# A change to a kernel

A Trainium2 kernel in raw Bass. Each change is traced through the code before it is run; then its result is given, and at the end why.

## The inputs

From the reference program:

~~~python
D_MODEL = 1024
BATCH = 1
SEQ = 256
DEPTH = 1
DEC_BATCH = 8
DEC_SEQ = 16
PAST_LEN = 256
CHUNK = 64
S5_WIDTH = 512
S5_GROUP = 16
S5_GROUPS = S5_WIDTH // S5_GROUP
S5_STATE = 64
RET_HEADS = 4
RET_DK = 128
RET_DV = 256
RET_QK = RET_HEADS * RET_DK
RET_V = RET_HEADS * RET_DV
ROPE_BASE = 10000.0
MOE_GROUPS = 4
MOE_EXPERTS = 8
MOE_TOPK = 2
MOE_FF = 256
EPS = 1e-6
IN_SPLITS = (S5_WIDTH, RET_QK, RET_QK, RET_V, RET_V, D_MODEL, D_MODEL)
IN_WIDTH = S5_WIDTH + 2 * RET_QK + 2 * RET_V + 2 * D_MODEL
kernel_name = 'hybrid_s5_retention_hmoe_stream_step'
~~~

The reference program's inputs, by name, type and shape:

~~~text
x_prompt: float32 [1, 256, 1024]
x_sample: float32 [8, 16, 1024]
state_s5_re: float32 [1, 8, 32, 64]
state_s5_im: float32 [1, 8, 32, 64]
state_ret: float32 [1, 8, 4, 128, 256]
c_prompt: float32 [1, 1024]
c_sample: float32 [8, 1024]
w_ada: float32 [1, 1024, 6144]
b_ada: float32 [1, 6144]
norm1: float32 [1, 1024]
norm2: float32 [1, 1024]
w_in: float32 [1, 1024, 5632]
s5_a_re: float32 [1, 32, 64]
s5_a_im: float32 [1, 32, 64]
s5_log_dt: float32 [1, 32]
s5_b_re: float32 [1, 32, 64, 16]
s5_b_im: float32 [1, 32, 64, 16]
s5_c_re: float32 [1, 32, 16, 64]
s5_c_im: float32 [1, 32, 16, 64]
s5_d: float32 [1, 512]
s5_w_glu: float32 [1, 512, 512]
s5_b_glu: float32 [1, 512]
w_s5_out: float32 [1, 512, 1024]
w_ret_out: float32 [1, 1024, 1024]
w_out: float32 [1, 1024, 1024]
w_rg: float32 [1, 1024, 4]
b_rg: float32 [1, 4]
w_re: float32 [1, 4, 1024, 8]
b_re: float32 [1, 4, 8]
w1: float32 [1, 4, 8, 1024, 256]
w3: float32 [1, 4, 8, 1024, 256]
w2: float32 [1, 4, 8, 256, 1024]
final_norm: float32 [1024]
~~~

## The kernel

This version passes the check below. Parts that the changes do not touch are left out, as marked.

~~~python
import numpy as np
import concourse.bass as bass
from concourse import mybir
from contextlib import ExitStack
D = 1024
SEQ = 256
STREAMS = 8
FRAMES = 16
T = 3
NTOK = T * 128
KD = D // 128
S5W = 512
NST = 16
HEADS = 4
DK = 128
DV = 256
GROUPS = 4
EXPERTS = 8
NEXP = GROUPS * EXPERTS
FF = 256
EPS = 1e-6
# ... lines 22 to 24 left out
CAP = 64
PAIRS = NEXP // 2
# ... lines 27 to 34 stand in the diff
R_N = 872
def shape_constants():
# ... lines 37 to 65 left out
    r[:, R_ZM:R_ZM + 32] = (own * np.exp(lg[None, :, None] * (FRAMES - 1.0 - p % FRAMES)[:, None, None])).reshape(128, 32)
    n = np.arange(SEQ)
# ... lines 68 to 76 stand in the diff
        rec[:, k, :, 1] = rec[:, k, :, 0] + NTOK * k
    return {"c_keep": c, "c_spread": spread.reshape(128, -1), "c_ret": r, "c_mask": mask, "c_starts": starts,
            "c_rec": rec.reshape(128, -1)}
def build(nc, A):
    f32, i32, f32r = mybir.dt.float32, mybir.dt.int32, mybir.dt.float32r
    ALU, ACT, AX = mybir.AluOpType, mybir.ActivationFunctionType, mybir.AxisListType
    MUL, ADD, SUB = ALU.mult, ALU.add, ALU.subtract
    ctx = ExitStack()
    with ctx:
        def sem(name):
            return ctx.enter_context(nc.semaphore(name))
# ... lines 88 to 90 left out
        mem = [ctx.enter_context(nc.sbuf_tensor("weights", [128, WEIGHTS], f32)),
               ctx.enter_context(nc.sbuf_tensor("working", [128, WORDS - WEIGHTS], f32))]
# ... lines 93 to 97 left out
        def at(off, *shape, dt=None):
            n = int(np.prod(shape))
            assert off + n <= WEIGHTS or WEIGHTS <= off and off + n <= WORDS, (off, shape)
            v = mem[0][:, off:off + n] if off < WEIGHTS else mem[1][:, off - WEIGHTS:off - WEIGHTS + n]
            if dt is not None:
                v = v.bitcast(dt)
            return shaped(v, *shape)
# ... lines 105 to 118 left out
        PANEL, RING = 4096, 5
        UP, DOWN = KD * 2 * FF, 2 * D
# ... lines 121 to 127 stand in the diff
        adab = keep(512)
        stat = keep(64)
        rec = keep(2, T, META)
        wr = keep(KD, 36)
        B0 = (keep.next + 7) // 8 * 8
        W0 = B0 + 12288
        nT = at(B0, KD, NTOK)
        qk = at(B0 + 3072, 2, T, 512)
# ... lines 136 to 165 stand in the diff
        qT = ret(HEADS, NTOK)
        kT = ret(HEADS, NTOK)
# ... lines 168 to 238 left out
        ps = [ctx.enter_context(nc.psum_tensor(f"bank{i}", [128, 512], f32)) for i in range(8)]
# ... lines 240 to 242 left out
        free = [sem(f"bank{i}_free") for i in range(8)]
        act_own, dve_own, pool_own = sem("act_own"), sem("dve_own"), sem("pool_own")
# ... lines 245 to 252 stand in the diff
                 "xgT_ready h_done silu_ready hs_ready hTp_done hT_ready y_done y_copied gate_copied gidx_copied sidx_copied x3_ready y_summed y3_ssq y3_ms "
                 "y3_rstd yout_ready hf_out kv_out s0_out0 s0_out1 s0_out2 n2_out  y_out").split()
        S = {n: sem(n) for n in names}
        tally = {}
        class Own:
            def __init__(self, eng, own):
                self.eng, self.own = eng, own
            def __call__(self, ins, ready=None, frees=None):
                if frees is not None:
                    b, n = turns[frees]
                    ins.then_inc(free[b], 1)
# ... lines 264 to 268 left out
                ins.then_inc(s, 1)
# ... lines 270 to 273 left out
        def turn(name, bank=None):
            if bank is None:
                bank = (0, 1, 2, 3, 7)[rotating[0] % 5]
                rotating[0] += 1
            if uses[bank]:
                nc.tensor.wait_ge(free[bank], uses[bank])
            uses[bank] += 1
            turns[name] = (bank, uses[bank])
            return ps[bank]
        def filled(ins, name):
            ins.then_inc(full[turns[name][0]], 1)
        def multiplied(eng, name):
            b, n = turns[name]
            eng.wait_ge(full[b], n)
            return ps[b]
        def copied(eng, name):
            b, n = turns[name]
            eng.wait_ge(free[b], n)
# ... lines 292 to 295 left out
        split_keys = [("in", p) for p in range(1, 7)] + panels[panels.index(("in", 7)):]
# ... lines 297 to 324 left out
        ident = const[:, C_ID:C_ID + 128]
        @block.tensor
        def _(pe):
            mm = nc.tensor.matmul
            def transposes(name, pieces, bank=None):
                o = turn(name, bank)
                for off, n, m, piece in pieces:
                    ins = nc.tensor.transpose(o[0:n, off:off + m], piece, ident[0:m, 0:m])
                filled(ins, name)
            def ada(m):
                o = turn(("ada", m))
                for k in range(KD):
# ... lines 337 to 340 left out
                    for j in range(4):
                        ins = mm(o[32 * j:32 * j + 32, :], condT[:, k, :],
                                 panel(key, 2, 2048)[:, k % 2, 512 * j:512 * j + 512], start=k == 0, stop=k == KD - 1)
                filled(ins, ("ada", m))
            def adaT(m):
                copied(pe, ("ada", m))
                transposes(("adaT", m), [(128 * c, 128, 128, modrow[:, m, 128 * c:128 * c + 128]) for c in range(4)])
# ... lines 348 to 356 stand in the diff
                        pe.wait_ge(S[ready], k // 2 + 1)
                    for n, (x, w) in enumerate(((high, whi), (high, wlo), (low, whi))):
                        ins = mm(o[:, :], x[:, k, 128 * t:128 * t + 128], w[:, k, lo:lo + 512],
# ... lines 360 to 362 left out
            def chan_gemm(name, key, c, rhs, kt, of=None):
                wv = panel(key, kt, 512)
                o = turn(name)
                for k in range(kt):
                    if of:
                        copied(pe, (of, k))
                    ins = mm(o[:, 0:NTOK], wv[:, k, 128 * c:128 * c + 128], rhs[:, k, :], start=k == 0, stop=k == kt - 1)
                filled(ins, name)
                last_turn[key] = name
# ... lines 372 to 377 stand in the diff
            for k in range(3, 6):
                x_transposes(k)
            pe.wait_ge(S["silu_c"], 1)
            ada(0)
            adaT(0)
# ... lines 383 to 423 stand in the diff
            pe.wait_ge(S["rope_done"], 4)
            for r, n in ((0, "qT"), (1, "kT")):
# ... lines 426 to 434 left out
            def head(h):
                lo = DV * h
# ... lines 437 to 441 left out
                for b2 in range(4):
                    o = turn(("kvs", h, b2))
                    for r in range(2):
                        ins = mm(o[:, DV * r:DV * r + DV], kz[:, 2 * b2 + r, :], vv[:, 2, lo:lo + DV], start=True, stop=True)
# ... lines 446 to 570 left out
            def down(t, u):
# ... lines 572 to 576 left out
                for hf in range(2):
                    for k in range(2):
                        for e in range(2):
                            o_ = 1024 * k + 512 * hf
                            ins = mm(ps[5 + hf][64 * e:64 * e + 64, :], hT[:, u, k, 64 * e:64 * e + 64],
# ... lines 582 to 608 left out
            with pe.If(passes > 1):
                with pe.Fori(PAIRS // 2, passes * (PAIRS // 2)) as t:
                    for u in range(2):
                        rows_by_channel(t, u)
                        up(t, u)
                        hidden_by_channel(t, u)
# ... lines 615 to 622 stand in the diff
                if key == ("in", 8):
                    sp.wait_ge(S["s0_in1"], 16 * 3)
                for j in last_users(i):
                    multiplied(sp, last_turn[panels[j]])
                if key == ("in", 7):
                    sp.wait_ge(S["high_moved"], 1)
                n = 2048 if key[0] == "glu" else PANEL
# ... lines 630 to 639 stand in the diff
            def free_place(lo, hi):
                for j in last_users(len(panels), (lo, hi)):
                    multiplied(sp, last_turn[panels[j]])
            for u in range(2):
                free_place(u * 2 * UP, (u + 1) * 2 * UP)
                sp.dma_start(wup[:, u], A["p_up"][u, :, :, :]).then_inc(S[f"up_in{u}"], 16)
                if u == 0:
                    sp.wait_ge(S["hf_out"], 16)
                free_place(4 * UP + u * 2 * DOWN, 4 * UP + (u + 1) * 2 * DOWN)
                sp.dma_start(wdown[:, u], A["p_down"][u, :, :, :]).then_inc(S[f"down_in{u}"], 16)
            def load(t, m, u):
                sp.wait_ge(S["h_done"], 2 * t + u - 1)
                sp.dma_start(wup[:, u], A["p_up"][2 * m + u, :, :, :]).then_inc(S[f"up_in{u}"], 16)
                sp.wait_ge(S["y_done"], 2 * t + u - 1)
                sp.dma_start(wdown[:, u], A["p_down"][2 * m + u, :, :, :]).then_inc(S[f"down_in{u}"], 16)
            multiplied(sp, ("g2", 1, 1))
            sp.wait_ge(S["n2_ssq"], T)
            sp.dma_start(wup2[:, 1], A["p_up"][2, :, 1, :]).then_inc(S["spare_in"], 16)
            sp.wait_ge(S["n2_out"], 16 * T)
            sp.dma_start(wup2[:, 0], A["p_up"][2, :, 0, :]).then_inc(S["spare_in"], 16)
            sp.wait_ge(S["h_done"], 1)
# ... lines 661 to 665 left out
            sp.dma_start(wdown[:, 0], A["p_down"][4, :, :, :]).then_inc(S["down_in0"], 16)
# ... lines 667 to 670 left out
            sp.wait_ge(S["np_ready"], 1)
# ... lines 672 to 676 left out
            sp.wait_ge(S["rows_out"], 1)
            for t in range(T):
                sp.dma_start(ys[:, t], y_d.rearrange("(k t p) d -> t p k d", k=2, t=T)[t]).then_inc(S[f"ys_in{t}"], 16)
        @block.scalar
        def _(act):
            run = Own(act, act_own)
            A_ = nc.scalar.activation
            cp = nc.scalar.copy
            act.dma_start(vecs[:, 0:V_N], A["vecs"]).then_inc(S["vecs_in"], 16)
# ... lines 686 to 703 stand in the diff
                for n, (half, vec, j) in enumerate(pieces):
                    run(cp(scsh[:, vec, 4 * j:4 * j + 4, :], o[:, :, 2 * half + j, 0:NCOND]),
                        frees=("adaT", m) if n == len(pieces) - 1 else None)
# ... lines 707 to 714 left out
            def leading_parts(key):
                panel_arrived(act, key)
                high_place_free(act, key)
                run(cp(panel_high(key, PANEL, 1), panel(key, PANEL, 1)), "w_high")
# ... lines 719 to 754 stand in the diff
                    run(cp(qk[:, p - 1, t, :], o[:, :]), frees=("in", p, t))
                elif p <= 4:
                    run(cp(vv[:, t, 512 * (p - 3):512 * (p - 3) + 512], o[:, :]), frees=("in", p, t))
                else:
# ... lines 759 to 770 stand in the diff
            for n, dst in (("qT", qT), ("kT", kT)):
# ... lines 772 to 774 left out
            act.wait_ge(S["oT_ready"], 4)
# ... lines 776 to 881 left out
            for t in range(T):
                act.wait_ge(S["yout_ready"], t + 1)
                act.dma_start(A["o_y"][t, :, :], yout[:, t, :]).then_inc(S["y_out"], 16)
# ... lines 885 to 887 left out
        def _(dve):
            run = Own(dve, dve_own)
            tt, ts, stt = nc.vector.tensor_tensor, nc.vector.tensor_scalar, nc.vector.scalar_tensor_tensor
            tred = nc.vector.tensor_reduce
            def bc(v, axis, n):
                v = v.unsqueeze(axis)
# ... lines 894 to 901 stand in the diff
            run(tt(d_(1), are, d_(0), MUL), "expin_ready")
# ... lines 903 to 910 left out
            run(stt(d_(3), d_(7), -c2, d_(3), MUL, ADD))
# ... lines 912 to 920 stand in the diff
            run(tt(d_(8), d_(2), d_(6), MUL))
# ... lines 922 to 931 left out
            run(tt(d_(12), d_(9), are, MUL))
# ... lines 933 to 938 stand in the diff
                    dve.wait_ge(S["adab_in"], 16)
# ... lines 940 to 945 left out
            def modulate(name, sc, sh):
                for k in range(KD):
# ... lines 948 to 952 left out
                    run(tt(smp, smp, bc(scsh[:, sh, k, 1:NCOND], 2, FRAMES), ADD), frees=(name, k))
# ... lines 954 to 972 stand in the diff
            def split_panel(n):
# ... lines 974 to 976 left out
                split(panel(key, PANEL, 1), panel_high(key, PANEL, 1), panel_low(key, PANEL, 1), "w_split")
# ... lines 978 to 1024 stand in the diff
            for r in range(2):
# ... lines 1026 to 1250 left out
        def _(pool):
            run = Own(pool, pool_own)
            tt = nc.gpsimd.tensor_tensor
            def bc(v, axis, n):
                v = v.unsqueeze(axis)
# ... lines 1256 to 1316 stand in the diff
                pool.dma_start(s0[n % 3], A["s0"][n // 2, :, 4 * (n % 2):4 * (n % 2) + 4, :]).then_inc(S[f"s0_in{n % 3}"], 16)
            states_in(0)
# ... lines 1319 to 1321 left out
            pool.wait_ge(S["rope_done"], 4)
# ... lines 1323 to 1325 left out
            pool.dma_start(adab, A["b_ada"][2, :, :]).then_inc(S["adab_later_in"], 16)
            for h in range(HEADS):
                copied(pool, ("kvp", h))
                if h + 2 < HEADS:
                    copied(pool, ("s", h))
                    pool.dma_start(msk[:, h % 2, :], A["c_mask"][h + 2, :, :]).then_inc(S[f"mask_in{h % 2}"], 16)
                pool.dma_start(A["o_retp"][h, :, :], kvo).then_inc(S["kv_out"], 16)
                for n in (2 * h, 2 * h + 1):
                    copied(pool, ("kvs", h, 2 * (n % 2) + 1))
                    pool.dma_start(A["o_rets"][h, :, 4 * (n % 2):4 * (n % 2) + 4, :], s0[n % 3]).then_inc(S[f"s0_out{n % 3}"], 16)
# ... lines 1336 to 1415 left out
def kernel(**inputs):
# ... lines 1417 to 1421 left out
    G, P, J = 32, 64, 16
# ... lines 1423 to 1441 left out
    by_chan = lambda a: a.reshape(-1, 128).T
    v = np.zeros((128, V_N), np.float32)
    v[:, V_DT:V_DT + NST] = by_state(np.repeat(g["s5_log_dt"][l][:, None], P, 1))
    v[:, V_ARE:V_ARE + NST] = by_state(g["s5_a_re"][l])
# ... lines 1446 to 1464 stand in the diff
    arrays["h0"] = C(h0.reshape(128, -1))
# ... lines 1466 to 1476 left out
    A = {}
    for name, a in arrays.items():
        A[name] = nc.dram_tensor(f"in_{name}", a.shape, mybir.dt.from_np(a.dtype), kind="ExternalInput").ap()
    outs = {"o_y": (T, 128, D), "o_s5": (128, 2 * NST * NCOND), "o_retp": (HEADS, DK, DV), "o_rets": (HEADS, DK, STREAMS, DV)}
    for name, shape in outs.items():
        A[name] = nc.dram_tensor(f"out_{name}", shape, mybir.dt.float32, kind="ExternalOutput").ap()
# ... lines 1483 to 1490 left out
~~~

## The check

Each version is built for the chip and then run in the instruction-level simulator with its race detector on. The run must end, and the outputs must be finite and agree with the reference within bounds. A version can fail by a data race, a semaphore race, a deadlock, NaN or inf, wrong values, a read of memory that it has not written, or a refusal by the build. The simulator fills memory that was never written with NaN and refuses most reads of bytes that still belong to an earlier tile.

## Change 1, to the kernel above

~~~diff
--- before.py
+++ after.py
@@ -27,8 +27,11 @@
 MAXPASS = NTOK // CAP
 META = 3
 NO_ROW = 4096
-V_DT, V_ARE, V_AIM, V_N1, V_N2, V_D, V_BG, V_BR = 0, 16, 32, 48, 56, 64, 68, 72
-V_N = 73
+LC = 4
+NCH = NTOK // LC
+NPC = SEQ // LC
+V_DT, V_ARE, V_AIM, V_N1, V_N2, V_D, V_BG, V_BR = 0, 16, 32, 48, 56, 64, 80, 84
+V_N = 85
 C_ID, C_UP, C_ONE, C_IOTA, C_PAR, C_PAIR, C_REV, C_PT, C_HALF = 0, 128, 256, 384, 512, 544, 576, 608, 613
 C_N = 616
 R_ROPE, R_XI, R_KD, R_ZM = 0, 768, 832, 840
@@ -68,9 +71,9 @@
     full = np.exp(lg[:, None, None] * np.abs(n[:, None] - n[None, :])) * (n[:, None] // CHUNK <= n[None, :] // CHUNK)
     same = np.exp(lg[:, None, None] * np.abs(p[:, None] - p[None, :])) * (p[:, None] // FRAMES == p[None, :] // FRAMES)
     mask = np.concatenate([full[:, 0:128, :], full[:, 128:256, 128:256], same], 2).astype(f)
-    starts = np.ones((128, NTOK), f)
+    starts = np.ones((128, NCH), f)
     starts[:, 0] = 0.0
-    starts[:, SEQ::FRAMES] = 0.0
+    starts[:, NPC::FRAMES // LC] = 0.0
     rec = np.zeros((128, 2, T, META), f)
     for k in range(2):
         rec[:, k, :, 0] = p[:, None] + 128 * np.arange(T) - NO_ROW
@@ -121,7 +124,7 @@
         assert WEIGHTS == 4 * (UP + DOWN)
         keep = Region(WEIGHTS, WORDS)
         const = keep(C_N)
-        vecs = keep(76)
+        vecs = keep(88)
         condT = keep(KD, 32)
         modrow = keep(3, 512)
         scsh = keep(4, KD, NCOND)
@@ -136,30 +139,40 @@
         vv = at(B0 + 6144, T, 1024)
         gg = at(B0 + 9216, T, 1024)
         gates = at(B0 + 3072, T, 2048)
-        x_in = at(B0 + 6144, T, D)
-        bbraw = at(B0 + 9216, 2, NST, 32)
-        bbar = at(B0 + 10240, 2, NST, 32)
-        btmp = at(B0 + 11264, 2, NST, 32)
-        sqj = at(B0 + 11264, 1024)
+        x_in = at(B0 + 3072, T, D)
+        sqj = at(B0, 1024)
+        condraw = at(B0 + 1024, KD, 32)
+        bt_most = at(B0 + 6144, 6, 512)
+        rot = at(B0 + 9216, 2, NST, NCH)
         early = Region(RING * PANEL, WEIGHTS)
         zT = early(4, NTOK)
-        pw = early(2, NST, 40)
-        ptmp = early(2, NST, 8)
-        starts = early(NTOK)
+        bd = at(RING * PANEL, 2, NST, 32)
+        ctraw = at(RING * PANEL + 1024, 2, NST, 16)
+        h0 = early(2, NST, STREAMS)
+        h0s = early(2, NST, STREAMS)
         hfin = early(2, NST, NCOND)
+        starts = early(NCH)
+        decay = early(4, NCH)
+        bt_last = early(2, 512)
+        disc = modrow[:, 1, 0:14 * NST].rearrange("p (n s) -> p n s", n=14)
+        al = modrow[:, 1, 224:384].rearrange("p (r s l) -> p r s l", r=2, s=NST)
+        fm = modrow[:, 1, 384:512].rearrange("p (r s m) -> p r s m", r=2, s=NST)
         rc = at(WORDS - R_N, R_N)
         work = Region(W0, WORDS - R_N)
-        uT = work(4, NTOK)
-        rot = work(2, 2, 2, NTOK)
-        rtmp = work(2, NTOK)
-        m4 = work(4, NTOK)
-        condraw = at(work.next - 4 * NTOK, KD, 32)
-        hri = work(2, 2, NTOK)
-        decay = work(2, NTOK)
-        btp = work(2, 4, 128)
-        ct = work(2, NST, 32)
-        h0 = work(2, NST, STREAMS)
-        disc = work(14, NST)
+        U = work(NST, NCH)
+        uT = at(W0, 4, NTOK)
+        m4 = work(4, 4 * NCH)
+        hb = work(2, 2, 4, NCH + 1)
+        bst = at(W0, 2, NST, LC, 32)
+        bbraw = at(W0 + 4096, 2, NST, 16)
+        ctmp = at(W0 + 1536, 2, NST, 5, 16)
+        pq = work(2, NST, 5, 32)
+        toep = work(NST, 128)
+        rtmp = at(work.next - NST * 128, 2, NST, 32)
+        bprod = at(4 * PANEL, 4, NST, LC, 16)
+        def bt(i, r):
+            v = bt_most[:, i // 2] if i < 12 else bt_last[:, i // 2 - 6]
+            return v[:, 128 * (2 * (i % 2) + r):128 * (2 * (i % 2) + r) + 128]
         oT = uT
         W1 = W0 + 1536
         ret = Region(W1, WORDS - R_N)
@@ -245,8 +258,8 @@
         panel_in = [sem(f"panel_in{i}") for i in range(RING)]
         names = ("const_in cond_in vecs_in x_in starts_in bb_in ct_in h0_in adab_in adab_later_in wr_in rec_in ret_in mask_in0 mask_in1 "
                  "s0_in0 s0_in1 s0_in2 spread_in x2_in fn_in ys_in0 ys_in1 ys_in2 "
-                 "silu_c x_ssq x_ms x_rstd xn_ready scales1 scales3 prompt_xT prompt_x2T disc_exp expin_ready ang_ready disc_sin rotation_ready zeros_ready "
-                 "bbar_ready bt_copied decay_ready rot_ready h_ready y_read h_copied z_ready oT_ready rope_done "
+                 "silu_c x_ssq x_ms x_rstd xn_ready scales1 scales3 prompt_xT prompt_x2T disc_exp expin_ready ang_ready disc_sin rotation_ready bst_zero pq_zero "
+                 "bst_ready bd_ready bt_copied pq_ready diag_ready toep_copied u_copied decay_ready rot_ready scanned h_ready y_read z_ready oT_ready rope_done "
                  "qx_zero qx_ready kd_ready kz_ready o_ssq o_ms o_rstd og_ready merged x2_ready "
                  "n2_ssq n2_ms n2_rstd xn2_ready e_in_ready e_out_ready sel_ready records_ready later_records cval_ready cval2_ready "
                  "np_ready xg_zero w_split w_split_rest w_high n1_high n1_split high_moved oT_split ogT_split mT_split up_in0 up_in1 spare_in down_in0 down_in1 gathered0 gathered1 scattered0 scattered1 rows_out tr_done "
@@ -348,9 +361,10 @@
             def split_gemm(name, key, t, high, low, kt, width=512, lo=0, ready=None):
                 whi, wlo = panel_high(key, kt, width), panel_low(key, kt, width)
                 n = split_keys.index(key)
-                pe.wait_ge(S["w_split"], n + 1)
-                if 1 <= n <= 5:
-                    pe.wait_ge(S["w_split_rest"], n)
+                if n:
+                    pe.wait_ge(S["w_split"], n)
+                if n <= 5:
+                    pe.wait_ge(S["w_split_rest"], n + 1)
                 o = turn(name)
                 for k in range(kt):
                     if ready and k % 2 == 0:
@@ -372,6 +386,10 @@
             def x_transposes(k, bank=None):
                 transposes(("xT", k), [(128 * t, 128, 128, x_in[:, t, 128 * k:128 * k + 128]) for t in range(T)], bank)
             pe.wait_ge(S["const_in"], 16)
+            pe.wait_ge(S["bst_ready"], 4)
+            for g in range(8):
+                transposes(("BT", g), [(128 * n, 128, 128, bst[:, n % 2, 2 * g + n // 2].rearrange("p m c -> p (m c)"))
+                                       for n in range(4)])
             pe.wait_ge(S["xn_ready"], T)
             for k in range(3):
                 x_transposes(k, 4 + k)
@@ -383,41 +401,59 @@
             for k in range(6, KD):
                 x_transposes(k)
             panel_arrived(pe, ("in", 0))
-            for c in range(4):
+            def chunk_inputs(a):
+                pe.wait_ge(S["u_copied"], 16 * (a + 1))
+                pe.wait_ge(S["bt_copied"], 8)
+                for r in range(2):
+                    o = turn(("bu", a, r), 5 + r)
+                    for q in range(4):
+                        ins = mm(o[:, NCH * q:NCH * q + NCH], bt(4 * a + q, r), U[:, 4 * a + q, :], start=True, stop=True)
+                    filled(ins, ("bu", a, r))
+            def within_chunks(a):
+                if a == 0:
+                    pe.wait_ge(S["pq_ready"], 4)
+                    pe.wait_ge(S["bd_ready"], 1)
+                    pe.wait_ge(S["diag_ready"], 1)
+                o = turn(("T", a))
+                mm(o[:, :], ident, toep[:, 4 * a:4 * a + 4, :].rearrange("p q c -> p (q c)"), start=True, stop=False,
+                   skip_group_check=True)
+                for q in range(4):
+                    i = 4 * a + q
+                    for r in range(2):
+                        for m in range(LC):
+                            ins = mm(o[32 * m:32 * m + 32, 128 * q + 32 * m:128 * q + 128], bd[:, r, i, :],
+                                     pq[:, r, i, 0:LC - m, :].rearrange("p l c -> p (l c)"), start=False,
+                                     stop=q == 3 and r == 1, skip_group_check=True)
+                filled(ins, ("T", a))
+            def y_sum(a):
+                pe.wait_ge(S["toep_copied"], a + 1)
+                pe.wait_ge(S["h_ready"], a + 1)
+                o = turn(("y", a), 4)
+                for q in range(4):
+                    i = 4 * a + q
+                    part = o[:, NCH * q:NCH * q + NCH]
+                    mm(part, toep[:, i, :], U[:, i, :], start=True, stop=False)
+                    for r in range(2):
+                        ins = mm(part, pq[:, r, i, 1:5, :].rearrange("p l c -> p (l c)"), hb[:, a % 2, r, q, 0:NCH],
+                                 start=False, stop=r == 1)
+                filled(ins, ("y", a))
+            def u_chunk(c):
                 chan_gemm(("u", c), ("in", 0), c, nT, KD, "xT" if c == 0 else None)
-            def b_transposes(a):
-                if a == 0:
-                    pe.wait_ge(S["bbar_ready"], 2)
-                transposes(("BT", a), [(128 * r, 128, 128, at(B0 + 10240 + 512 * r + 128 * a, 128)) for r in range(2)])
-            def bu(i):
-                a, q = divmod(i, 4)
-                if q == 0:
-                    copied(pe, ("u", a))
-                    pe.wait_ge(S["bt_copied"], 8 * (a + 1))
-                for r in range(2):
-                    o = turn(("bu", i, r), 5 + r)
-                    filled(mm(o[:, 0:NTOK], btp[:, r, q, :], uT[:, a, :], start=True, stop=True), ("bu", i, r))
-            def y_sum(i):
-                a, q = divmod(i, 4)
-                pe.wait_ge(S["h_ready"], 2 * (i + 1))
-                if q == 0:
-                    turn(("y", a), 4)
-                if i == 0:
-                    pe.wait_ge(S["ct_in"], 16)
-                mm(ps[4][32 * q:32 * q + 32, 0:NTOK], ct[:, 0, i, :], hri[:, i % 2, 0, :], start=True, stop=False)
-                ins = mm(ps[4][32 * q:32 * q + 32, 0:NTOK], ct[:, 1, i, :], hri[:, i % 2, 1, :], start=False, stop=True)
-                ins.then_inc(S["y_read"], 1)
-            b_transposes(0)
+            u_chunk(0)
+            u_chunk(1)
+            chunk_inputs(0)
+            u_chunk(2)
+            u_chunk(3)
+            within_chunks(0)
             for j in range(18):
-                if j < NST:
-                    bu(j)
-                    if j % 4 == 3 and j < NST - 1:
-                        b_transposes(j // 4 + 1)
                 key = ("in", 1 + j // 3)
                 split_gemm((*key, j % 3), key, j % 3, high1, nTlow, KD, ready="n1_split")
-                if j >= 2:
-                    y_sum(j - 2)
-            pe.wait_ge(S["z_ready"], 4)
+                if j in (0, 2, 4):
+                    chunk_inputs(j // 2 + 1)
+                    within_chunks(j // 2 + 1)
+                if j in (1, 3, 5, 7):
+                    y_sum(j // 2)
+            pe.wait_ge(S["z_ready"], 64)
             panel_arrived(pe, ("glu", 0))
             for c in range(4):
                 chan_gemm(("glu", c), ("glu", 0), c, zT, 4)
@@ -615,8 +651,10 @@
                         down(t, u)
         @block.sync
         def _(sp):
+            sp.dma_start(bbraw, A["bb"]).then_inc(S["bb_in"], 16)
             for t in range(T):
                 sp.dma_start(x_in[:, t, :], A["x"][t, :, :]).then_inc(S["x_in"], 16)
+            sp.dma_start(ctraw, A["ct"]).then_inc(S["ct_in"], 16)
             for i, key in enumerate(panels):
                 if key == ("ada", 2, 2):
                     sp.wait_ge(S["s0_in0"], 16 * 2)
@@ -630,10 +668,8 @@
                 d = src[key[0]][4 * key[1] + key[2] if key[0] == "ada" else key[1], :, :]
                 sp.dma_start(at(place[i] * PANEL, n), d).then_inc(panel_in[place[i]], 16)
                 if key == ("in", 0):
-                    sp.dma_start(bbraw, A["bb"]).then_inc(S["bb_in"], 16)
                     sp.dma_start(starts, A["c_starts"]).then_inc(S["starts_in"], 16)
                     sp.dma_start(h0, A["h0"]).then_inc(S["h0_in"], 16)
-                    sp.dma_start(ct, A["ct"]).then_inc(S["ct_in"], 16)
                     sp.dma_start(wr, A["w_router"]).then_inc(S["wr_in"], 16)
                     sp.dma_start(rec, A["c_rec"]).then_inc(S["rec_in"], 16)
                     sp.dma_start(rc, A["c_ret"]).then_inc(S["ret_in"], 16)
@@ -686,18 +722,23 @@
             act.dma_start(condraw, A["condT"]).then_inc(S["cond_in"], 16)
             act.dma_start(const, A["c_keep"]).then_inc(S["const_in"], 16)
             act.dma_start(adab, A["b_ada"][0, :, :]).then_inc(S["adab_in"], 16)
+            act.wait_ge(S["vecs_in"], 16)
+            run(A_(disc[:, 0, :], vecs[:, V_DT:V_DT + NST], ACT.Exp), "disc_exp")
+            act.wait_ge(S["expin_ready"], 1)
+            run(A_(disc[:, 2, :], disc[:, 1, :], ACT.Exp), "disc_exp")
+            run(A_(disc[:, 1, :], disc[:, 1, :], ACT.Exp, scale=float(LC)), "disc_exp")
+            act.wait_ge(S["ang_ready"], 1)
+            run(A_(disc[:, 5, :], disc[:, 4, :], ACT.Sin), "disc_sin")
+            run(A_(disc[:, 6, :], disc[:, 4, :], ACT.Sin, scale=0.5), "disc_sin")
             act.wait_ge(S["cond_in"], 16)
             run(A_(condT, condraw, ACT.Silu), "silu_c")
             act.wait_ge(S["x_in"], 16 * T)
             for t in range(T):
                 run(A_(sqj, x_in[:, t, :], ACT.Square, accum_out=stat[:, t:t + 1]), "x_ssq")
-            act.wait_ge(S["vecs_in"], 16)
-            run(A_(disc[:, 0, :], vecs[:, V_DT:V_DT + NST], ACT.Exp), "disc_exp")
-            act.wait_ge(S["expin_ready"], 1)
-            run(A_(disc[:, 2, :], disc[:, 1, :], ACT.Exp), "disc_exp")
-            act.wait_ge(S["ang_ready"], 1)
-            run(A_(disc[:, 5, :], disc[:, 4, :], ACT.Sin), "disc_sin")
-            run(A_(disc[:, 6, :], disc[:, 4, :], ACT.Sin, scale=0.5), "disc_sin")
+            for g in range(8):
+                o = multiplied(act, ("BT", g))
+                run(cp(bt_most[:, g] if g < 6 else bt_last[:, g - 6], o[:, :]), "bt_copied")
+                run(cp(stat[:, 60:61], o[:, 0:1]), frees=("BT", g))
             def mod_columns(m):
                 o = multiplied(act, ("adaT", m)).rearrange("p (c j s) -> p c j s", c=4, j=4)
                 pieces = [(h, v, j) for h, v in {0: [(0, 0), (1, 1)], 1: [(1, 2)], 2: [(0, 3)]}[m] for j in range(2)]
@@ -719,36 +760,37 @@
             for k in range(KD):
                 copied(act, ("xT", k))
             run(cp(high1, nT), "n1_high")
-            leading_parts(("in", 1))
-            for c in range(4):
+            def u_out(c):
                 o = multiplied(act, ("u", c))
-                run(cp(uT[:, c, :], o[:, 0:NTOK]), frees=("u", c))
-            def bt_copy(a):
+                for q in range(4):
+                    for m in range(LC):
+                        run(cp(U[32 * m:32 * m + 32, 4 * c + q, :], o[32 * q:32 * q + 32, m:NTOK:LC]), "u_copied")
+                run(cp(stat[:, 60:61], o[:, 0:1]), frees=("u", c))
+            def decays(a):
                 if a == 0:
-                    act.wait_ge(S["zeros_ready"], 1)
-                else:
-                    multiplied(act, ("bu", 4 * a - 1, 1))
-                o = multiplied(act, ("BT", a))
-                for r in range(2):
-                    for q in range(4):
-                        run(cp(btp[32 * q:32 * q + 32, r, q, :], o[32 * q:32 * q + 32, 128 * r:128 * r + 128]), "bt_copied")
-                run(cp(stat[:, 60:61], o[:, 0:1]), frees=("BT", a))
-            def decays(i):
-                if i == 0:
                     act.wait_ge(S["starts_in"], 16)
                 else:
-                    act.wait_ge(S["h_ready"], 2 * i)
-                run(A_(decay, starts.unsqueeze(1).broadcast_to([128, 2, NTOK]), ACT.Copy, scale=disc[:, 2, i:i + 1]), "decay_ready")
-            def last_states(i):
-                act.wait_ge(S["h_ready"], 2 * i + 2)
-                for r in range(2):
-                    run(cp(hfin[:, r, i, :], hri[:, i % 2, r, SEQ - 1::FRAMES]), "h_copied")
-            bt_copy(0)
+                    act.wait_ge(S["scanned"], 2 * a)
+                for q in range(4):
+                    run(A_(decay[:, q, :], starts, ACT.Copy, scale=disc[:, 1, 4 * a + q:4 * a + q + 1]), "decay_ready")
+            def toep_out(a):
+                o = multiplied(act, ("T", a))
+                run(cp(toep[:, 4 * a:4 * a + 4, :].rearrange("p q c -> p (q c)"), o[:, :]), "toep_copied")
+                run(cp(stat[:, 60:61], o[:, 0:1]), frees=("T", a))
+            def z_out(a):
+                o = multiplied(act, ("y", a))
+                for q in range(4):
+                    for m in range(LC):
+                        run(A_(zT[32 * q:32 * q + 32, a, m:NTOK:LC], o[32 * m:32 * m + 32, NCH * q:NCH * q + NCH], ACT.Gelu_apprx_tanh),
+                            "z_ready")
+                run(cp(stat[:, 60:61], o[:, 0:1]), frees=("y", a))
+            decays(0)
+            u_out(0)
+            leading_parts(("in", 1))
+            for c in range(1, 4):
+                u_out(c)
+            toep_out(0)
             for j in range(18):
-                if j < NST:
-                    decays(j)
-                if j % 4 == 3 and j < NST - 1:
-                    bt_copy(j // 4 + 1)
                 p, t = 1 + j // 3, j % 3
                 o = multiplied(act, ("in", p, t))
                 if p <= 2:
@@ -759,12 +801,13 @@
                     run(A_(gg[:, t, 512 * (p - 5):512 * (p - 5) + 512], o[:, :], ACT.Silu), frees=("in", p, t))
                 if t == 0 and p < 6:
                     leading_parts(("in", p + 1))
-                if j < NST:
-                    last_states(j)
+                if j in (0, 2, 4):
+                    decays(j // 2 + 1)
+                    toep_out(j // 2 + 1)
+                if j in (1, 3, 5, 7):
+                    z_out(j // 2)
+            act.wait_ge(S["h_ready"], 4)
             act.dma_start(A["o_s5"], hfin).then_inc(S["hf_out"], 16)
-            for a in range(4):
-                copied(act, ("y", a))
-                run(A_(zT[:, a, :], zT[:, a, :], ACT.Gelu_apprx_tanh), "z_ready")
             for c in range(4):
                 o = multiplied(act, ("glu", c))
                 run(A_(uT[:, c, :], o[:, 0:NTOK], ACT.Sigmoid, bias=vecs[:, V_BG + c:V_BG + c + 1]), frees=("glu", c))
@@ -894,8 +937,13 @@
                 shape = list(v.shape)
                 shape[axis] = n
                 return v.broadcast_to(shape)
-            dve.wait_ge(S["x_ssq"], T)
-            run(ts(stat[:, 4:7], stat[:, 0:3], 1.0 / D, EPS, MUL, ADD), "x_ms")
+            def x_mean_squares():
+                dve.wait_ge(S["x_ssq"], T)
+                run(ts(stat[:, 4:7], stat[:, 0:3], 1.0 / D, EPS, MUL, ADD), "x_ms")
+            def x_scaled():
+                dve.wait_ge(S["x_rstd"], 1)
+                for t in range(T):
+                    run(ts(x_in[:, t, :], x_in[:, t, :], stat[:, 48 + t:49 + t], None, MUL), "xn_ready")
             are, aim = vecs[:, V_ARE:V_ARE + NST], vecs[:, V_AIM:V_AIM + NST]
             d_ = lambda n: disc[:, n, :]
             dve.wait_ge(S["disc_exp"], 1)
@@ -912,9 +960,6 @@
             run(stt(d_(4), d_(7), -c3, d_(3), MUL, ADD))
             PI = 3.1415925
             run(ts(d_(4), d_(4), PI, -PI, ALU.min, ALU.max), "ang_ready")
-            dve.wait_ge(S["x_rstd"], 1)
-            for t in range(T):
-                run(ts(x_in[:, t, :], x_in[:, t, :], stat[:, 48 + t:49 + t], None, MUL), "xn_ready")
             dve.wait_ge(S["disc_sin"], 2)
             run(tt(d_(7), d_(6), d_(6), MUL))
             run(ts(d_(6), d_(7), -2.0, 1.0, MUL, ADD), "rotation_ready")
@@ -933,6 +978,43 @@
             run(tt(d_(13), d_(8), aim, MUL))
             run(tt(d_(12), d_(12), d_(13), SUB))
             run(tt(d_(12), d_(12), d_(10), MUL))
+            def product(out, a, b, re=True):
+                t1, t2 = (stat_tmp[:, n] for n in range(2))
+                n = out.shape[-1]
+                x, y = (0, 1) if re else (1, 0)
+                run(tt(t1[:, :, 0:n], a[0], b[x], MUL))
+                run(tt(t2[:, :, 0:n], a[1], b[y], MUL))
+                run(tt(out, t1[:, :, 0:n], t2[:, :, 0:n], SUB if re else ADD))
+            stat_tmp = bt_last[:, 0, 0:64].rearrange("p (a s n) -> p a s n", a=2, s=NST)
+            run(nc.vector.memset(al[:, 0, :, 0], 1.0))
+            run(nc.vector.memset(al[:, 1, :, 0], 0.0))
+            run(tt(al[:, 0, :, 1], d_(2), d_(6), MUL))
+            run(nc.vector.tensor_copy(al[:, 1, :, 1], d_(9)))
+            for n in (1, 2):
+                lo, hi = (1, 2) if n == 1 else (1, 3)
+                by = [al[:, r, :, n:n + 1].broadcast_to([128, NST, n]) for r in range(2)]
+                for r in range(2):
+                    product(al[:, r, :, hi:hi + n], [al[:, r2, :, lo:lo + n] for r2 in range(2)], by, r == 0)
+            for r in range(2):
+                run(nc.vector.tensor_copy(fm[:, r, :, 3], d_(11 + r)))
+            for r in range(2):
+                product(fm[:, r, :, 2:3], [fm[:, r2, :, 3:4] for r2 in range(2)], [al[:, r2, :, 1:2] for r2 in range(2)], r == 0)
+            for r in range(2):
+                product(fm[:, r, :, 0:2], [fm[:, r2, :, 2:4] for r2 in range(2)],
+                        [al[:, r2, :, 2:3].broadcast_to([128, NST, 2]) for r2 in range(2)], r == 0)
+            dve.wait_ge(S["bb_in"], 16)
+            by_lag = lambda v, n: bc(v, 2, n)
+            by_chan = lambda v: bc(v, 3, 16)
+            for n, (x, y) in enumerate(((0, 0), (1, 1), (0, 1), (1, 0))):
+                run(tt(bprod[:, n], by_chan(fm[:, x]), by_lag(bbraw[:, y], LC), MUL))
+            x_mean_squares()
+            dve.wait_ge(S["bst_zero"], 1)
+            for r, op in ((0, SUB), (1, ADD)):
+                for par in range(2):
+                    half = slice(64 * par, 64 * par + 64)
+                    run(tt(bst[half, r, :, :, 16 * par:16 * par + 16], bprod[half, 2 * r], bprod[half, 2 * r + 1], op), "bst_ready")
+            x_scaled()
+            run(nc.vector.tensor_copy(bd, bst[:, :, :, LC - 1, :]), "bd_ready")
             def mod_rows(m):
                 o = multiplied(dve, ("ada", m))
                 if m == 0:
@@ -954,19 +1036,22 @@
             mod_rows(0)
             scales(1, V_N1, 0)
             modulate("xT", 1, 0)
-            fre, fim = bc(d_(11), 2, 32), bc(d_(12), 2, 32)
-            dve.wait_ge(S["bb_in"], 16)
-            run(tt(btmp[:, 0], bbraw[:, 0], fre, MUL))
-            run(tt(btmp[:, 1], bbraw[:, 1], fim, MUL))
-            run(tt(bbar[:, 0], btmp[:, 0], btmp[:, 1], SUB), "bbar_ready")
-            run(tt(btmp[:, 0], bbraw[:, 1], fre, MUL))
-            run(tt(btmp[:, 1], bbraw[:, 0], fim, MUL))
-            run(tt(bbar[:, 1], btmp[:, 0], btmp[:, 1], ADD), "bbar_ready")
+            dve.wait_ge(S["ct_in"], 16)
+            dve.wait_ge(S["pq_zero"], 1)
+            dve.wait_ge(S["bt_copied"], 8)
+            for r in range(2):
+                run(tt(ctmp[:, 0], by_lag(ctraw[:, 0], 5), by_chan(al[:, r]), MUL))
+                run(tt(ctmp[:, 1], by_lag(ctraw[:, 1], 5), by_chan(al[:, 1 - r]), MUL))
+                for par in range(2):
+                    half = slice(64 * par, 64 * par + 64)
+                    dst = pq[half, r, :, :, 16 * par:16 * par + 16]
+                    if r == 0:
+                        run(tt(dst, ctmp[half, 0], ctmp[half, 1], SUB), "pq_ready")
+                    else:
+                        run(stt(dst, ctmp[half, 0], -1.0, ctmp[half, 1], MUL, SUB), "pq_ready")
             dve.wait_ge(S["h0_in"], 16)
             for r in range(2):
-                run(tt(h0[:, r], h0[:, r], bc(d_(2), 2, STREAMS), MUL))
-            dve.wait_ge(S["ct_in"], 16)
-            run(ts(ct[:, 1], ct[:, 1], -1.0, None, MUL))
+                run(tt(h0s[:, r], h0[:, r], bc(d_(1), 2, STREAMS), MUL))
             def split(v, high, low, ready):
                 run(nc.vector.tensor_copy(high, v))
                 run(tt(low, v, high, SUB), ready)
@@ -978,47 +1063,48 @@
             def lesser_parts(n):
                 key = split_keys[n]
                 dve.wait_ge(S["w_high"], n + 1)
-                part = slice(0, PANEL // 4 if n else PANEL)
+                part = slice(0, PANEL // 4)
                 run(tt(panel_low(key, PANEL, 1)[:, part], panel(key, PANEL, 1)[:, part], panel_high(key, PANEL, 1)[:, part], SUB),
                     "w_split")
-            lesser_parts(0)
             dve.wait_ge(S["n1_high"], 1)
             multiplied(dve, ("u", 3))
             for k in range(0, KD, 2):
                 run(tt(nTlow[:, k:k + 2, :], nT[:, k:k + 2, :], high1[:, k:k + 2, :], SUB), "n1_split")
-            def state_tile(i):
-                turns_ = rot[:, (i // 2) % 2, :, i % 2, :]
+            def states(a):
+                turns_ = rot[:, :, 4 * a:4 * a + 4, :].rearrange("p r q c -> p r (q c)")
                 m = [m4[:, n, :] for n in range(4)]
                 twice = lambda v: bc(v, 1, 2)
-                dve.wait_ge(S["rot_ready"], 2 * (i // 2 + 1))
+                by_pair = lambda v: v.rearrange("p r (q c) -> p r q c", q=4)
+                if a == 0:
+                    dve.wait_ge(S["rot_ready"], 1)
                 for r in range(2):
-                    o = multiplied(dve, ("bu", i, r))[:, 0:NTOK]
-                    run(tt(m4[:, r::2, :], turns_, twice(o), MUL), frees=("bu", i, r))
+                    o = multiplied(dve, ("bu", a, r))[:, 0:4 * NCH]
+                    run(tt(m4[:, r::2, :], turns_, twice(o), MUL), frees=("bu", a, r))
                 run(tt(m[0], m[0], m[3], ADD))
                 run(tt(m[1], m[1], m[2], SUB))
-                run(tt(m4[:, 0:2, SEQ::FRAMES], m4[:, 0:2, SEQ::FRAMES], h0[:, :, i, :], ADD))
-                dve.wait_ge(S["decay_ready"], i + 1)
-                flat = lambda v: v.rearrange("p r t -> p (r t)")
-                run(nc.vector.tensor_tensor_scan(flat(m4[:, 2:4, :]), flat(decay), flat(m4[:, 0:2, :]), 0.0, MUL, ADD))
-                if i >= 2:
-                    dve.wait_ge(S["y_read"], i - 1)
-                    dve.wait_ge(S["h_copied"], 2 * (i - 1))
-                h = hri[:, i % 2]
-                run(tt(m4[:, 0:2, :], turns_, twice(m[2]), MUL))
-                run(tt(h[:, ::-1, :], turns_, twice(m[3]), MUL))
-                run(tt(h[:, 0, :], m[0], h[:, 0, :], SUB), "h_ready")
-                run(tt(h[:, 1, :], m[1], h[:, 1, :], ADD), "h_ready")
-            def skip(a):
-                o = ps[4]
-                dve.wait_ge(S["y_read"], 4 * (a + 1))
-                run(stt(zT[:, a, :], uT[:, a, :], vecs[:, V_D + a:V_D + a + 1], o[:, 0:NTOK], MUL, ADD), frees=("y", a))
-            for i in range(NST):
-                state_tile(i)
-                if i % 3 == 1 and i // 3 < 5:
-                    lesser_parts(i // 3 + 1)
-                if i % 4 == 1 and i > 4:
-                    skip(i // 4 - 1)
-            skip(3)
+                first = by_pair(m4[:, 0:2, :])[:, :, :, NPC::FRAMES // LC]
+                run(tt(first, first, h0s[:, :, 4 * a:4 * a + 4, :], ADD))
+                dve.wait_ge(S["decay_ready"], 4 * (a + 1))
+                for r in range(2):
+                    run(nc.vector.tensor_tensor_scan(m[2 + r], decay.rearrange("p q c -> p (q c)"), m[r], 0.0, MUL, ADD), "scanned")
+                if a >= 2:
+                    multiplied(dve, ("y", a - 2))
+                h = hb[:, a % 2, :, :, 1:NCH + 1]
+                turns_, tmp = by_pair(turns_), by_pair(m4[:, 0:2, :])
+                run(tt(m4[:, 0:2, :], rot[:, :, 4 * a:4 * a + 4, :].rearrange("p r q c -> p r (q c)"), twice(m[2]), MUL))
+                for r in range(2):
+                    run(tt(h[:, r], turns_[:, 1 - r], m[3].rearrange("p (q c) -> p q c", q=4), MUL))
+                run(tt(h[:, 0], tmp[:, 0], h[:, 0], SUB))
+                run(tt(h[:, 1], tmp[:, 1], h[:, 1], ADD))
+                if a < 2:
+                    run(nc.vector.memset(hb[:, a % 2, :, :, 0], 0.0))
+                run(nc.vector.tensor_copy(hfin[:, :, 4 * a:4 * a + 4, :], hb[:, a % 2, :, :, NPC::FRAMES // LC]))
+                run(nc.vector.tensor_copy(hb[:, a % 2, :, :, NPC:NCH:FRAMES // LC], h0[:, :, 4 * a:4 * a + 4, :]), "h_ready")
+            for a in range(4):
+                states(a)
+                lesser_parts(a + 1)
+            lesser_parts(5)
+            multiplied(dve, ("y", 3))
             dve.wait_ge(S["ret_in"], 16)
             rope = rc[:, R_ROPE:R_ROPE + 768].rearrange("p (t s d) -> p t s d", t=T, s=4)
             tmp = [rtm[:, n] for n in range(4)]
@@ -1256,61 +1342,53 @@
                 shape = list(v.shape)
                 shape[axis] = n
                 return v.broadcast_to(shape)
-            run(nc.gpsimd.memset(btp, 0.0), "zeros_ready")
+            run(nc.gpsimd.memset(bst, 0.0), "bst_zero")
+            run(nc.gpsimd.memset(pq, 0.0), "pq_zero")
             half = const[:, C_HALF:C_HALF + 3]
             pool.wait_ge(S["const_in"], 16)
+            pool.wait_ge(S["rotation_ready"], 1)
+            cpy = nc.gpsimd.tensor_copy
+            re, im = rot[:, 0], rot[:, 1]
+            run(cpy(re[:, :, 0], disc[:, 6, :]))
+            run(cpy(im[:, :, 0], disc[:, 5, :]))
+            for n in range(2):
+                x, y = re[:, :, 0], im[:, :, 0]
+                run(tt(rtmp[:, 0, :, 0], x, x, MUL))
+                run(tt(rtmp[:, 1, :, 0], y, y, MUL))
+                run(tt(rtmp[:, 1, :, 1], x, y, MUL))
+                run(tt(x, rtmp[:, 0, :, 0], rtmp[:, 1, :, 0], SUB))
+                run(tt(y, rtmp[:, 1, :, 1], rtmp[:, 1, :, 1], ADD))
+            def doubled(n):
+                cr, ci = re[:, :, n - 1:n].broadcast_to([128, NST, n]), im[:, :, n - 1:n].broadcast_to([128, NST, n])
+                ar, ai = re[:, :, 0:n], im[:, :, 0:n]
+                ta, tb = rtmp[:, 0, :, 0:n], rtmp[:, 1, :, 0:n]
+                run(tt(ta, ar, cr, MUL))
+                run(tt(tb, ai, ci, MUL))
+                run(tt(re[:, :, n:2 * n], ta, tb, SUB))
+                run(tt(ta, ar, ci, MUL))
+                run(tt(tb, ai, cr, MUL))
+                run(tt(im[:, :, n:2 * n], ta, tb, ADD))
+            for n in (1, 2, 4, 8):
+                doubled(n)
             pool.wait_ge(S["x_ms"], 1)
             run(tt(stat[:, 48:51], stat[:, 4:7], half, ALU.pow), "x_rstd")
-            pool.wait_ge(S["rotation_ready"], 1)
-            pre, pim = pw[:, 0], pw[:, 1]
-            cpy = nc.gpsimd.tensor_copy
-            run(nc.gpsimd.memset(pre[:, :, 16:40], 1.0))
-            run(nc.gpsimd.memset(pim[:, :, 16:40], 0.0))
-            run(cpy(pre[:, :, 0], disc[:, 6, :]))
-            run(cpy(pim[:, :, 0], disc[:, 5, :]))
-            def doubled(o, n):
-                cr, ci = pre[:, :, o + n - 1:o + n].broadcast_to([128, NST, n]), pim[:, :, o + n - 1:o + n].broadcast_to([128, NST, n])
-                ar, ai = pre[:, :, o:o + n], pim[:, :, o:o + n]
-                ta, tb = ptmp[:, 0, :, 0:n], ptmp[:, 1, :, 0:n]
-                run(tt(ta, ar, cr, MUL))
-                run(tt(tb, ai, ci, MUL))
-                m = min(n, (16 if o == 0 else 15) - n)
-                run(tt(pre[:, :, o + n:o + n + m], ta[:, :, 0:m], tb[:, :, 0:m], SUB))
-                run(tt(ta, ar, ci, MUL))
-                run(tt(tb, ai, cr, MUL))
-                run(tt(pim[:, :, o + n:o + n + m], ta[:, :, 0:m], tb[:, :, 0:m], ADD))
-            for n in (1, 2, 4, 8):
-                doubled(0, n)
-            run(cpy(pre[:, :, 17], pre[:, :, 15]))
-            run(cpy(pim[:, :, 17], pim[:, :, 15]))
-            for n in (1, 2, 4, 8):
-                doubled(17, n)
-            pool.wait_ge(S["silu_c"], 1)
+            for n in (16, 32):
+                doubled(n)
+            for r in range(2):
+                run(cpy(rot[:, r, :, NPC:NCH].rearrange("p s (b k) -> p s b k", k=FRAMES // LC),
+                        bc(rot[:, r, :, 0:FRAMES // LC], 2, STREAMS)), "rot_ready" if r else None)
+            run(tt(toep, bc(const[:, C_ID:C_ID + 128], 1, NST), bc(vecs[:, V_D:V_D + NST], 2, 128), MUL), "diag_ready")
             def lesser_parts(n):
-                key, part = split_keys[n], slice(PANEL // 4, PANEL)
+                key, part = split_keys[n], slice(PANEL // 4 if n else 0, PANEL)
                 pool.wait_ge(S["w_high"], n + 1)
                 run(tt(panel_low(key, PANEL, 1)[:, part], panel(key, PANEL, 1)[:, part], panel_high(key, PANEL, 1)[:, part], SUB),
                     "w_split_rest")
-            for a in range(NST // 2):
-                if a in (2, 4, 5, 6):
-                    lesser_parts({2: 1, 4: 2, 5: 3, 6: 4}[a])
-                if a >= 2:
-                    pool.wait_ge(S["h_ready"], 4 * (a - 1))
-                tmp = rtmp.rearrange("p i (a b) -> p i a b", b=16)
-                for i in range(2):
-                    n = 2 * a + i
-                    tv = [bc(pw[:, r, n, 16:40], 2, 16) for r in range(2)]
-                    bv = [bc(pw[:, r, n, 0:16], 1, 24) for r in range(2)]
-                    dst = [rot[:, a % 2, r, i, :].rearrange("p (a b) -> p a b", b=16) for r in range(2)]
-                    for r, op in ((0, SUB), (1, ADD)):
-                        run(tt(tmp[:, 0], tv[0], bv[r], MUL))
-                        run(tt(tmp[:, 1], tv[1], bv[1 - r], MUL))
-                        run(tt(dst[r], tmp[:, 0], tmp[:, 1], op), "rot_ready" if i else None)
-            lesser_parts(5)
+            for n in range(6):
+                lesser_parts(n)
             copied(pool, ("ada", 0))
             pool.dma_start(adab, A["b_ada"][1, :, :]).then_inc(S["adab_later_in"], 16)
             copied(pool, ("y", 3))
-            pool.wait_ge(S["h_copied"], 2 * NST)
+            pool.wait_ge(S["h_ready"], 4)
             for h in range(2):
                 pool.dma_start(msk[:, h, :], A["c_mask"][h, :, :]).then_inc(S[f"mask_in{h}"], 16)
             def states_in(n):
@@ -1446,19 +1524,19 @@
     v[:, V_AIM:V_AIM + NST] = by_state(g["s5_a_im"][l])
     v[:, V_N1:V_N1 + KD] = by_chan(g["norm1"][l])
     v[:, V_N2:V_N2 + KD] = by_chan(g["norm2"][l])
-    v[:, V_D:V_D + 4] = by_chan(g["s5_d"][l])
+    v[:, V_D:V_D + NST] = np.tile(g["s5_d"][l].reshape(NST, 32).T, (LC, 1))
     v[:, V_BG:V_BG + 4] = by_chan(g["s5_b_glu"][l])
     v[0:GROUPS, V_BR] = g["b_rg"][l]
     v[GROUPS:36, V_BR] = g["b_re"][l].reshape(-1)
     arrays["vecs"] = v
-    bb = np.zeros((128, 2, NST, 32), np.float32)
-    ct = np.zeros((128, 2, NST, 32), np.float32)
+    bb = np.zeros((128, 2, NST, J), np.float32)
+    ct = np.zeros((128, 2, NST, J), np.float32)
     for r, (bn, cn) in enumerate((("s5_b_re", "s5_c_re"), ("s5_b_im", "s5_c_im"))):
         b = g[bn][l].reshape(NST, 2, P, J)
         c = g[cn][l].reshape(NST, 2, J, P)
         for par in range(2):
-            bb[P * par:P * par + P, r, :, J * par:J * par + J] = b[:, par].transpose(1, 0, 2)
-            ct[P * par:P * par + P, r, :, J * par:J * par + J] = c[:, par].transpose(2, 0, 1)
+            bb[P * par:P * par + P, r] = b[:, par].transpose(1, 0, 2)
+            ct[P * par:P * par + P, r] = c[:, par].transpose(2, 0, 1)
     arrays["bb"] = bb.reshape(128, -1)
     arrays["ct"] = ct.reshape(128, -1)
     h0 = np.stack([g[n][l].reshape(STREAMS, NST, 128).transpose(2, 1, 0) for n in ("state_s5_re", "state_s5_im")], 1)
~~~

### Trace

1. Hunks in order.
   - Constants: LC=4, NCH=96, NPC=64; V_N=85; `starts` is now per chunk.
   - Layout: x_in, sqj, condraw, rot, bt_most, bprod, bst, ctmp, U, hb, pq, toep, rtmp move or appear. `bd` and `ctraw` are laid at RING*PANEL. disc, al and fm go into modrow[:, 1].
   - Semaphores: bst_zero, pq_zero, bst_ready, bd_ready, pq_ready, diag_ready, toep_copied, u_copied, scanned. h_copied goes, and y_read loses its visible use.
   - PE: BT transposes first, then chunk_inputs (banks 5, 6), within_chunks (rotating banks), y_sum (bank 4).
   - SP: bb and ct load early.
   - ACT: discretisation first; u_out, decays, toep_out, z_out.
   - DVE: powers, bst, bd, pq, states. Pool: rot, toep diagonal, lesser parts. Host: arrays of 16 columns.

2. Small regions. disc takes 14*16=224 columns, al 2*16*5=160 (to 384), fm 2*16*4=128 (to 512), so modrow row 1 is filled exactly. early: 1536+256+256+288+96+384+1024=3840 of 4096 words. V_D spans 64..79 and V_BG starts at 80; vecs is kept at 88 for V_N=85. work asks 1536+1536+1552+5120+2048=11792 words against 11744 before, with 12 more for vecs. WORDS is in a left-out line; growth is 60 words and the total cannot be formed.

3. Powers. `(1, 2) if n == 1 else (1, 3)`: n=1 gives al[2]=al[1]², n=2 gives al[3:5]=al[1:3]*al[2]. fm[3]=f, fm[2]=f·a, fm[0:2]=fm[2:4]·a². Row m of bst thus carries a^(3-m), matching U's row block 32m for time 4c+m. stat_tmp is 64 words of bt_last, used before ACT's BT copies, which come after `bst_ready`. The arithmetic holds.

4. rot. The angle is squared twice for 4θ, then doubled with n=1..32 gives 64 entries, and 8 streams of 4 fill 64..95. rtmp (1024 words) lies in toep's space, and Pool writes toep last. rot ends at B0+12288=W0. It shares gg's bytes, but gg is first written at j=12, past ACT's z_out(3) at j=7, which needs y 3, which needs h_ready 4. That one is ordered.

5. bt_most shares vv. The last read is chunk_inputs(3) at PE j=4; vv is first written after `multiplied(act, ("in", 3, 0))` at j=6. The skill's TensorE page says matmuls complete in program order, so that fullness covers the read. x_in shares qk; its last read is the transposes, also before in 1.

6. bst sits on U, m4 and part of hb (4096 words), bbraw on 4096..4608. ctmp is written after `bt_copied` 8. U is written after u 0, which needs the DVE's modulate, which follows the bd copy on the DVE. Could U overwrite bst before bd reads it? No, by that chain.

7. Counts. u_copied: 16 per c, wait 16(a+1). z_ready: 4*16=64, wait 64. scanned: 2 per a, decays(a) waits 2a. decay_ready: 4 per a, wait 4(a+1). bst_ready: 4. pq_ready: 4. hfin takes columns 64, 68, ..., 96 of 97, nine in all, equal to NCOND.

8. Deadlock? DVE: states(a), then lesser_parts(a+1) waiting w_high a+2. ACT raises w_high 2 at j=0, 3 at j=3, 4 at j=6. PE needs h_ready 2 at j=3 (before lesser_parts(2)), 3 at j=5 (w_high 3 from ACT j=3), 4 at j=7 (w_high 4 from ACT j=6). decays(3) at j=4 waits scanned 6, from states(2), which needs w_high 3 from j=3. No visible cycle; high_place_free's body is left out.

9. bprod at 4*PANEL fills ring slot 4. SP's panel loads show only `last_users(i)` waits, nothing on bst_ready. Which panel gets slot 4 first is in a left-out line, so this stays undecided.

10. bd's lifetime. `zT = early(4, NTOK)` is the first piece of Region(RING*PANEL, ...), so it covers offsets 0..1535 there. `bd = at(RING * PANEL, 2, NST, 32)` covers 0..1023, with (r, i) at 512r+32i. Is every read of bd done before zT is written?
   - PE reads `bd[:, r, i, :]` in within_chunks(a): a=0 before the loop, a=1 at j=0, a=2 at j=2, a=3 at j=4.
   - ACT writes `zT[32*q:32*q+32, a, m:NTOK:LC]` in z_out(0) at j=1. Over q and m this is all 128 partitions and offsets 0..383, meaning bd r=0, i=0..11.
   - within_chunks(2) at j=2 reads r=0, i=8..11, offsets 256..383.

   The bytes overlap.

11. Is there an order? z_out(0) waits for `full` of y 0 alone, issued at PE j=1. PE then runs in(1,2), chunk_inputs(2), within_chunks(2).
   - The PE waits there: `w_split_rest` and `n1_split`, u_copied and bt_copied, all old; bu banks 5 and 6, freed by the DVE; T 2's bank. Rotating turns run T0, in(1,0), T1, in(1,1), in(1,2), T2, five apart, so T2 reuses T0's bank, freed in toep_out(0) before the loop. in(1,2) reuses the turn before T0, equally old.
   - y 0's release of bank 4 is first needed by y_sum(1) at j=3.
   - The DVE reaching bu 1's release does not wait on z_out(0): decays(0) and `leading_parts(("in", 2))`, which it awaits, precede z_out(0) on ACT.

   Nothing puts the ACT write after the PE read, nor before it.

12. The next trip is worse. z_out(1) at ACT j=3 writes offsets 384..767, and within_chunks(3) at j=4 reads r=0, i=12..15 at 384..511. PE passes y_sum(1) only after bank 4 was freed behind z_out(0), so z_out(0)'s write is ordered ahead of j=4, but that has hit i=0..11 only. z_out(1) against T3 is again unordered. Any lost bd value would also spoil the Toeplitz block. ctraw (1024..1535) is read only while pq is built, before y 0, so it is safe.

13. Operands: T's matmul output is 32 partitions at 32m, width 32(4-m), equal to the pq slice of LC-m lags; the first, full-width start clears the bank. Pool touches no PSUM. No refusal shows.

14. Weighing. The bd/zT overlap is present on every schedule, with no wait joining the two engines, and the race detector should report it at z_out(0) against within_chunks(2). Wrong values would be the later symptom. The undecided bprod slot would be the same kind of fault. Forecast: a data race in SBUF.

Verdict before the run: it fails with a data race (chance of passing: 7 in 100).

### Result

The version failed with a data race.

~~~text
RaceCondition: Single-core race (core 0)
READ(weights) without proper synchronization with prior op WRITE(weights) which is Activation instruction #127, but this READ is only synchronized with Activation instructions through #119.
Prior Instruction I-3206 : ACT Activation wait:S[bank4_full]>=2 out=[dt.float32@weights_set+20480:[[24576, 32], [4, 96]]] in=[dt.float32@bank4_set:[[512, 32], [1, 96]], 0, 1, 0] func=ActivationFunctionType.Gelu_apprx_tanh  update:S[z_ready]++1
Current Instruction I-430 :  PE Matmult out=[dt.float32@bank7_set:[[512, 32], [1, 128]]] in=[dt.float32@working_set+21864:[[28624, 128], [1, 128]], dt.float32@weights_set+20736:[[24576, 128], [1, 32]]] start_tensor_calc=False stop_tensor_calc=False tile_size=(128, 32) tile_position=(0, 0) 
~~~

## Trying a fix

Steps 10 to 12 found this. The message's ACT write at weights+20480 is z_out(0) into zT; the PE read at 20736, offset 256, is within_chunks(2) reading bd, i=8. The repair must put every bd read ahead of y 0, whose full count z_out(0) awaits.

~~~diff
--- before.py
+++ after.py
@@ -445,5 +445,6 @@
             u_chunk(2)
             u_chunk(3)
-            within_chunks(0)
+            for a in range(4):
+                within_chunks(a)
             for j in range(18):
                 key = ("in", 1 + j // 3)
@@ -451,5 +452,4 @@
                 if j in (0, 2, 4):
                     chunk_inputs(j // 2 + 1)
-                    within_chunks(j // 2 + 1)
                 if j in (1, 3, 5, 7):
                     y_sum(j // 2)
@@ -790,5 +790,6 @@
             for c in range(1, 4):
                 u_out(c)
-            toep_out(0)
+            for a in range(4):
+                toep_out(a)
             for j in range(18):
                 p, t = 1 + j // 3, j % 3
@@ -804,5 +805,4 @@
                 if j in (0, 2, 4):
                     decays(j // 2 + 1)
-                    toep_out(j // 2 + 1)
                 if j in (1, 3, 5, 7):
                     z_out(j // 2)
~~~

All four T groups now precede y 0 on the PE, so its full count covers every bd read before zT is written. T1 to T3 reuse the banks of u 0 to u 2, which ACT frees before toep_out; the T groups need nothing from states, so no cycle shows. Counts and space stay the same. The remaining risk is a fault the first one hid: a later overlay, or panel slot 4 under bprod. A pass is likelier than not. Chance of passing: 73 in 100.

The patched version passed the check.

The run confirms the cure in the simulator; the patched version was not run on a chip. The bd reads end before y 0, at the price of T 1 to T 3 interleaving with the projection loop. "must put every bd read ahead of y 0" is too strong: T 3 first meets `z_out(1)`, so preceding y 1 would do, and T 1 already preceded y 0.

## Why change 1 failed

Accesses to the same bytes by two engines, at least one of them a write, need waits that order them: that rule comes from the message and the code. The Trainium skill's TensorE page adds that matmuls complete in program order, so a wait on y 0 covers T groups issued before it, not after it. Before the change, `ct` and `bbar` lay outside zT. A chip can be harmed too: Gelu output could replace weights that T still needs (not run).

The trace in hindsight. The forecast was right. Steps 10 and 11 decided it and name the reported pair. Step 5 is false in "The last read is chunk_inputs(3) at PE j=4": that call has i=12..15 and reads `bt_last`, so the last `bt_most` read is `chunk_inputs(2)` at j=2. This does not change a conclusion. Step 2 is false in "growth is 60 words": `B0` is rounded up to a multiple of 8, so the 12 words for vecs move it by 8 or 16, and the growth is 56 or 64. Step 9's "show only `last_users(i)` waits" leaves out the waits for the keys `("ada", 2, 2)`, `("in", 8)` and `("in", 7)`, none of which is on `bst_ready`. Neither changes a conclusion. Step 12's second pair, `z_out(1)` against `within_chunks(3)`, is likely real; the patched version orders it as well. Steps 2, 8 and 9 met left-out lines; the pass settles space, deadlock and the bprod slot for the simulator.

To carry over. When a new buffer shares bytes with one that a later stage fills, compare each write of that stage with the last read of the old data in its bytes, and find the waits that order the two engines.
